# A change to a kernel

A Trainium2 kernel in raw Bass. Each change is traced through the code before it is run; then its result is given, and at the end why.

## The inputs

From the reference program:

~~~python
D_MODEL = 2048
BATCH = 1
SEQ = 256
DEPTH = 1
DEC_BATCH = 8
DEC_SEQ = 4
PAST_LEN = 2048
PAGE_SIZE = 128
D_MIX = D_MODEL
D_MLSTM = D_MIX // 2
N_HEADS = 4
HEAD_DIM = D_MLSTM // N_HEADS
D_CONV = D_MIX - D_MLSTM
CONV_WIDTH = 31
D_FF = 5632
CHUNK = 64
EPS = 1e-6
FFN_RES = 0.5
D_IN = 4 * D_MLSTM + 2 * D_CONV + 2 * N_HEADS
kernel_name = "hymba_mlstm_conformerconv_macaron_step"
_drawn_inputs = setup_inputs
def setup_inputs(seed: int = 0) -> dict:
    key = jax.random.key(seed)
    ks = iter(jax.random.split(key, 40))
    nrm = lambda shape, s: jax.random.normal(next(ks), shape, jnp.float32) * s
    gain = lambda shape: 1.0 + nrm(shape, 0.05)
    Lr = DEPTH
    b_f = jnp.broadcast_to(jnp.linspace(3.0, 6.0, N_HEADS, dtype=jnp.float32), (Lr, N_HEADS)) + nrm((Lr, N_HEADS), 0.01)
    return {
        "x_prompt": nrm((BATCH, SEQ, D_MODEL), 1.0),
        "x_sample": nrm((DEC_BATCH, DEC_SEQ, D_MODEL), 1.0),
        "state_mlstm_C": nrm((Lr, DEC_BATCH, N_HEADS, HEAD_DIM, HEAD_DIM), 0.1),
        "state_mlstm_n": nrm((Lr, DEC_BATCH, N_HEADS, HEAD_DIM), 0.1),
        "state_mlstm_m": nrm((Lr, DEC_BATCH, N_HEADS), 1.0),
        "state_conv": nrm((Lr, DEC_BATCH, CONV_WIDTH - 1, D_CONV), 0.5),
        "g_ffn1_pre": gain((Lr, D_MODEL)),
        "w_ffn1_gate": nrm((Lr, D_MODEL, D_FF), D_MODEL ** -0.5),
        "w_ffn1_up": nrm((Lr, D_MODEL, D_FF), D_MODEL ** -0.5),
        "w_ffn1_down": nrm((Lr, D_FF, D_MODEL), D_FF ** -0.5),
        "g_ffn1_post": gain((Lr, D_MODEL)),
        "g_mix_pre": gain((Lr, D_MODEL)),
        "w_in": nrm((Lr, D_MODEL, D_IN), D_MODEL ** -0.5),
        "b_igate": nrm((Lr, N_HEADS), 0.1),
        "b_fgate": b_f,
        "w_dw": nrm((Lr, CONV_WIDTH, D_CONV), CONV_WIDTH ** -0.5),
        "b_dw": nrm((Lr, D_CONV), 0.02),
        "g_conv_ln": gain((Lr, D_CONV)),
        "b_conv_ln": nrm((Lr, D_CONV), 0.02),
        "w_out": nrm((Lr, D_MIX, D_MODEL), D_MIX ** -0.5),
        "g_mix_post": gain((Lr, D_MODEL)),
        "g_ffn2_pre": gain((Lr, D_MODEL)),
        "w_ffn2_gate": nrm((Lr, D_MODEL, D_FF), D_MODEL ** -0.5),
        "w_ffn2_up": nrm((Lr, D_MODEL, D_FF), D_MODEL ** -0.5),
        "w_ffn2_down": nrm((Lr, D_FF, D_MODEL), D_FF ** -0.5),
        "g_ffn2_post": gain((Lr, D_MODEL)),
    }
def setup_inputs(seed=0):
    import zlib
    import numpy as np
    out = dict(_drawn_inputs(seed))
    spreads = {}
    factors = {'b_dw': 3.473, 'b_conv_ln': 7.614, 'g_ffn2_post': 3.455}
    for name, (base, spread) in spreads.items():
        noise = np.random.default_rng([zlib.crc32(name.encode()), seed]).standard_normal(out[name].shape)
        drawn = base * np.exp(spread * noise) if base else spread * noise
        out[name] = __import__('jax').numpy.asarray(drawn.astype(out[name].dtype))
    for name, factor in factors.items():
        out[name] = (out[name] * factor).astype(out[name].dtype)
    return out
~~~

## The kernel

This version passes the check below. Parts that the changes do not touch are left out, as marked.

~~~python
from contextlib import ExitStack
import concourse.bass as bass
import concourse.mybir as mybir
import numpy as np
F32 = mybir.dt.float32
F32R = mybir.dt.float32r
ALU = mybir.AluOpType
ACT = mybir.ActivationFunctionType
AX_X = mybir.AxisListType.X
P = 128
D_MODEL = 2048
D_FF = 5632
SEQ = 256
NB, NT = 8, 4
NS = NB * NT
TOK = SEQ + NS
H, DH = 4, 256
DC = DH // P
# ... lines 19 to 25 left out
CH = 8
# ... lines 27 to 39 left out
PIECES = FFN2_P + FFN_PIECES
# ... lines 41 to 46 left out
R_BM, R_EM, R_GK, R_WI, ROWS = 0, TOK, 2 * TOK, 3 * TOK, 3 * TOK + NS
PADT = 1 + SEQ + NB * (1 + NT)
UP_W = HIST + SEQ + NB * (HIST + NT)
NEW_C = HIST * (1 + NB)
def at(base, per, i):
    return base if i is None else i * per + base
class Chain:
    def __init__(self, eng, sem):
        self.eng, self.sem, self.base, self.k, self.i, self.per = eng, sem, 0, 0, None, 0
    def link(self, ins):
        ins.then_inc(self.sem, 1)
        self.k += 1
        self.eng.wait_ge(self.sem, at(self.base + self.k, self.per, self.i))
    def enter(self, i, per):
        self.base, self.k, self.i, self.per = self.base + self.k, 0, i, per
    def leave(self, times):
        assert self.k == self.per, (self.k, self.per)
        self.base, self.k, self.i, self.per = self.base + self.per * times, 0, None, 0
def hybrid_layer_kernel(nc, stream, x_in, vecs, gate_vec, c_in, n_in, conv_in,
                        y_out, cp_out, np_out, cs_out, ns_out, m_out, conv_out):
    with ExitStack() as ctx:
        def sb(name, shape, dt=F32):
            return ctx.enter_context(nc.sbuf_tensor(name, shape, dt))
        def sem(name):
            return ctx.enter_context(nc.semaphore(name))
# ... lines 72 to 78 left out
        ident = sb("ident", [P, P])
        rstd = sb("rstd", [P, TOK])
        rpost = sb("rpost", [P, TOK])
        ssq = sb("ssq", [P, TOK])
        sq = sb("sq", [P, 2, TOK])
        scr = sb("scr", [P, 7, TOK])
        arena = [-(-nc.sbuf_base // 32) * 32]
        pad_bytes = -(-4 * PADT // 32) * 32
        def place(name, shape, dt=F32, where=None):
            t = nc.alloc_sbuf_tensor_at(name, shape, dt, offset=where if where is not None else arena[0])
            if where is None:
                arena[0] += -(-4 * int(np.prod(shape[1:])) // 32) * 32
            return t
        xl = place("xl", [P, XC, TOK], F32R)
        mix_at = arena[0]
        hh = place("hh", [P, FF_HALVES[0], TOK], F32R)
        hl = place("hl", [P, FF_HALVES[0], TOK], F32R)
        y_at = arena[0]
        y = place("y", [P, XC, TOK])
        y_end = arena[0]
        assert arena[0] <= nc.sbuf_usable_end, arena
        arena[0] = mix_at
        mh = place("mh", [P, D_MLSTM // P, TOK], F32R)
        ml = place("ml", [P, D_MLSTM // P, TOK], F32R)
        qkvo = place("qkvo", [P, 4, DC, TOK])
        yc = place("yc", [P, CC, TOK])
        c_at = arena[0]
        C = place("C", [P, NB, DC, DH])
# ... lines 107 to 112 left out
        cpr = place("cpr", [P, DC, DH])
        rows = place("rows", [H, ROWS])
        rowc = place("rowc", [H, TOK])
        bc = place("bc", [P, ROWS])
        vtok = place("vtok", [P, 2, DH])
        ktg = place("ktg", [P, 2, DH])
# ... lines 119 to 125 stand in the diff
        newc = place("newc", [P, 2, NEW_C])
        wcur = place("wcur", [P, 2, TAPS])
        bcur = place("bcur", [P, 2])
        ysum = sq[:, 0, :]
        sel = place("sel", [H, P])
        colc = place("colc", [P, 4])
        cols = place("cols", [NS, 2])
        gkm = place("gkm", [NS, NB])
        mask = place("mask", [NS, NB])
        gv = place("gv", [H, 2 + NB])
        n0 = place("n0", [P, H, DC, NB])
# ... lines 137 to 147 stand in the diff
        landed = [sem(f"piece_landed{s}") for s in range(SLOTS)]
        x_landed = [sem(f"x_landed{c}") for c in range(4)]
        vec_landed, small_landed = sem("vec_landed"), sem("small_landed")
        hi_ready = sem("hi_ready")
        lo_ready = [sem("lo_ready_even"), sem("lo_ready_odd")]
        piece_done = sem("piece_done")
        tile_evicted = sem("tile_evicted")
        consts_ready = sem("consts_ready")
        x_hi, x_ready, x_new = sem("x_hi"), sem("x_ready"), sem("x_new")
        sq_ready, ssq_added, ssq_clear = sem("sq_ready"), sem("ssq_added"), sem("ssq_clear")
        norm_sum, norm_var, norm_sd = sem("norm_sum"), sem("norm_var"), sem("norm_sd")
        sig_ready, gated, h_f32, h_hi, h_ready = (sem("sig_ready"), sem("gated"), sem("h_f32"),
                                                  sem("h_hi"), sem("h_ready"))
        dve_chain, act_chain, pool_chain = sem("dve_chain"), sem("act_chain"), sem("pool_chain")
        pads_ready, az_ready, e_ready, e1_ready, ln_ready = (sem("pads_ready"), sem("az_ready"), sem("e_ready"),
                                                             sem("e1_ready"), sem("ln_ready"))
        args_ready, rows_ready, m_ready = sem("args_ready"), sem("rows_ready"), sem("m_ready")
        sel_ready, rowsT_done, bc_ready, col_ready = (sem("sel_ready"), sem("rowsT_done"), sem("bc_ready"),
                                                      sem("col_ready"))
        hist_landed, hist_ready, sigb_ready, u_ready = (sem("hist_landed"), sem("hist_ready"),
# ... lines 168 to 175 stand in the diff
        osig_ready, hm_ready, hm_hi, mix_ready, kg_ready, kg_read = (
            sem("osig_ready"), sem("hm_ready"), sem("hm_hi"), sem("mix_ready"), sem("kg_ready"), sem("kg_read"))
        c_landed, stored, out_stored, small_stored = (sem("c_landed"), sem("c_stored"), sem("out_stored"),
                                                      sem("small_stored"))
        ln_sum, ln_mu, ln_cent, ln_sq, ln_sqsum, ln_var, ln_sd = (
            sem("ln_sum"), sem("ln_mu"), sem("ln_cent"), sem("ln_sq"), sem("ln_sqsum"), sem("ln_var"), sem("ln_sd"))
        ln_yn, ln_z, ln_sig, ln_silu, ln_hi, conv_ready = (
            sem("ln_yn"), sem("ln_z"), sem("ln_sig"), sem("ln_silu"), sem("ln_hi"), sem("conv_ready"))
        nn_ready = sem("nn_ready")
# ... lines 185 to 188 left out
        def padded(row, k):
            if k == 0:
                return row[:, 1:1 + SEQ]
            return row[:, 1 + SEQ:PADT].rearrange("h (b t) -> h b t", b=NB)[:, :, 1:1 + NT]
        def resets(row):
            return row[:, 1 + SEQ:PADT].rearrange("h (b t) -> h b t", b=NB)[:, :, 0:1]
        def compact(row, k):
# ... lines 196 to 201 stand in the diff
            return upad[:, j, HIST + SEQ:UP_W].rearrange("p (b w) -> p b w", b=NB)[:, :, off:off + n]
        @block.sync
        def _(sp):
            sp.dma_start(vec[:, :], vecs).then_inc(vec_landed, 16)
            for c in range(0, XC, 4):
# ... lines 207 to 223 left out
        def _(pe):
# ... lines 225 to 229 left out
            def multiply(T, g, j, k, mov_hi, mov_lo, first, last):
# ... lines 231 to 235 left out
                return pe.matmul(out, wl, mov_hi[:, k, :], start=False, stop=last)
            def project(T, g, tper, gper, i, x_from=None):
                tile_start(T, tper, i)
                for n in range(XC // CH):
                    piece_start(g + n, gper, i)
                    for j in range(CH):
# ... lines 242 to 244 left out
                        last = multiply(T, g + n, j, k, xh, xl, k == 0, k == XC - 1)
                    last.then_inc(piece_done, 1)
            def column_sums(n, out, src):
                pe.matmul(out, ones[:, :], src, start=True, stop=True).then_inc(norm_sum, 1)
            def down(T, g, per_tile, tiles, n_chunks, tper, gper, i, h_from):
                for f in range(tiles * n_chunks):
# ... lines 251 to 256 left out
                    last = multiply(T + t, g + f // CH, f % CH, k, hh, hl, k == 0, k == n_chunks - 1)
                    if f % CH == CH - 1:
                        last.then_inc(piece_done, 1)
# ... lines 260 to 285 left out
            def broadcast_rows(h):
# ... lines 287 to 291 left out
                half = ROWS // 2
                pe.matmul(bank[5][:, 0:half], sel[:, :], rows[:, 0:half], start=True, stop=True).then_inc(rowsT_done, 1)
                pe.matmul(bank[6][:, 0:half], sel[:, :], rows[:, half:ROWS], start=True, stop=True).then_inc(rowsT_done, 1)
                I4 = ident[0:H, 0:H]
# ... lines 296 to 298 left out
                pe.transpose(bank[4][0:NS, 16:20], rowc[:, SEQ:TOK], I4)
                pe.transpose(bank[4][0:NS, 20:24], rows[:, R_GK + SEQ:R_GK + TOK], I4).then_inc(rowsT_done, 1)
            def to_token_major(h):
                pe.wait_ge(tile_evicted, at(HEAD_T + 8, HEAD_TILES, h))
                for j, src in enumerate((2, 1)):
                    for c in range(DC):
                        mm = pe.transpose(bank[7][0:NS, (2 * j + c) * P:(2 * j + c + 1) * P],
                                          qkvo[:, src, c, SEQ:TOK], ident[:, :])
                mm.then_inc(tr_done, 1)
                pe.wait_ge(bc_ready, at(2, 2, h))
                for b, src in ((5, 2), (6, 1)):
                    for t in range(2):
                        for c in range(DC):
                            mm = pe.transpose(bank[b][:, (2 * t + c) * P:(2 * t + c + 1) * P],
                                              qkvo[:, src, c, t * P:(t + 1) * P], ident[:, :])
                    mm.then_inc(tr_done, 1)
# ... lines 315 to 330 stand in the diff
                    out = bank[5 + b % 2]
                    for c in range(DC):
                        if b < NB:
                            mm = pe.matmul(out[:, c * DH:(c + 1) * DH], ksm[:, b, c * P:(c + 1) * P], vs[:, :],
                                           start=True, stop=True)
                        else:
                            for t in range(2):
                                mm = pe.matmul(out[:, c * DH:(c + 1) * DH], ktg[:, t, c * P:(c + 1) * P],
                                               vtok[:, t, :], start=(t == 0), stop=(t == 1))
                    mm.then_inc(cu_done, 1)
            def scores(h):
                pe.wait_ge(col_ready, at(1, 1, h))
                k, q = qkvo[:, 1, :, :], qkvo[:, 0, :, :]
                for lo, n, s, m, l in ((0, SEQ, 0, P, 0), (SEQ, P, P, P, P), (SEQ + P, NS, SEQ, NS, SEQ)):
                    for c in range(DC):
                        mm = pe.matmul(bank[4][0:m, lo:lo + n], k[:, c, s:s + m], q[:, c, l:l + n],
                                       start=(c == 0), stop=(c == DC - 1))
                mm.then_inc(sc_done, 1)
            def attend(h):
                pe.wait_ge(st_ready, at(1, 1, h))
                pe.wait_ge(qc_evicted, at(1, 1, h))
                out = bank[7]
                pe.matmul(out[:, 0:SEQ], ones[:, :], st[:, 0:SEQ], start=True, stop=False, skip_group_check=True)
                pe.matmul(out[:, P:SEQ], ones[:, :], st[:, SEQ:SEQ + P], start=False, stop=True, skip_group_check=True)
                pe.matmul(out[:, SEQ:TOK], ones[0:NS, :], st[0:NS, SEQ + P:SEQ + P + NS],
                          start=False, stop=False, skip_group_check=True)
                for c in range(DC):
                    mm = pe.matmul(out[:, SEQ:TOK], ones[:, :], qwn[:, c, :], start=False, stop=(c == DC - 1),
                                   skip_group_check=True)
                mm.then_inc(num_done, 1)
                pe.wait_ge(cu_evicted, at(NB + 1, NB + 1, h))
                for e in range(DC):
                    out = bank[5 + e]
                    pe.matmul(out[:, 0:SEQ], vtok[:, 0, e * P:(e + 1) * P], st[:, 0:SEQ], start=True, stop=False,
                              skip_group_check=True)
# ... lines 366 to 371 stand in the diff
                    project(HEAD_T + q, HEAD_P + 2 * q, HEAD_TILES, 2 * HEAD_TILES, h)
                    if q == 4:
                        broadcast_rows(h)
                    if q == 8:
# ... lines 376 to 382 left out
            def out_half(T, g, q, lo, i, conv_from=None):
                piece_start(g, 8, i)
                for j in range(CH):
                    if lo:
                        if conv_from is not None:
                            pe.wait_ge(conv_ready, conv_from + j + 1)
                        last = multiply_conv(T, g, j)
                    else:
                        last = multiply(T, g, j, j, mh, ml, j == 0, False)
                last.then_inc(piece_done, 1)
# ... lines 393 to 400 left out
            pe.wait_ge(st_ready, H)
            pe.matmul(bank[4][:, 0:TOK], ones[:, :], ysum, start=True, stop=True).then_inc(ln_sum, 1)
            pe.wait_ge(mix_ready, 2 * H)
            for q in range(4):
# ... lines 405 to 411 stand in the diff
                    mm.then_inc(ln_sqsum, 1)
            for q in range(4):
                out_half(OUT_T + q, OUT_P + 4 + q, q, True, None, 0 if q == 0 else None)
            with pe.Fori(1, XC // 4) as i:
# ... lines 416 to 426 left out
        def _(act):
            def split_hi(g, per=0, i=None):
# ... lines 429 to 433 left out
                act.activation(whi[:, g % SLOTS, :], raw[:, g % SLOTS, :], ACT.Copy).then_inc(hi_ready, 1)
            def square(src, n):
                if n >= 2:
                    act.wait_ge(ssq_added, n - 1)
                act.activation(sq[:, n % 2, :], src, ACT.Square).then_inc(sq_ready, 1)
            def norm_root(k, scale):
                act.wait_ge(norm_var, k + 1)
                act.activation(scr[:, 6, :], scr[:, 5, :], ACT.Sqrt, scale=scale).then_inc(norm_sd, 1)
            def x_operands(pre, n_new, n_sq):
                for c in range(XC):
# ... lines 444 to 447 left out
                    act.activation(xh[:, c, :], x[:, c, :], ACT.Copy, scale=gain(pre, c)).then_inc(x_hi, 1)
                    square(x[:, c, :], n_sq + c)
            def ffn(g, T, f_from, sq_from, norm_at):
                for half, n in enumerate(FF_HALVES):
                    def body(i, first):
                        for jj in range(2):
# ... lines 454 to 465 left out
                            act.activation(hh[:, jj if i is None else i * 2 + jj, :], scr[:, 4, :], ACT.Copy)\
# ... lines 467 to 475 left out
                    last = g + per * loops == PIECES
                    with act.Fori(0, loops - last) as i:
                        down_body(g, T, tiles, n, per, i, half, sq_from, 0)
                    if last:
# ... lines 480 to 482 left out
            def down_body(g, T, tiles, n, per, i, half, sq_from, d0):
                t = 0
                for p in range(per):
                    split_hi(g + p + LOOK, per, i)
                    if (p + 1) * CH >= (t + 1) * n:
                        if half == 1:
                            act.wait_ge(tile_evicted, at(T + t + 1, tiles, i))
                            act.wait_ge(ssq_added, at(sq_from + t - 1, tiles, i))
                            act.activation(sq[:, (sq_from + t) % 2, :], y[:, at(d0 + t, tiles, i), :],
# ... lines 492 to 504 left out
            act.activation(scr[0:H, 3, :], scr[0:H, 2, :], ACT.Exp, scale=-1.0).then_inc(e_ready, 1)
# ... lines 506 to 508 left out
            for k in range(2):
                act.activation(compact(rows[:, R_EM:R_EM + TOK], k), padded(mrun, k), ACT.Exp, scale=-1.0)\
                   .then_inc(rows_ready, 1)
            act.activation(rows[:, R_GK:R_GK + TOK], scr[0:H, 6, :], ACT.Exp).then_inc(rows_ready, 1)
            act.activation(rows[:, R_WI:ROWS], scr[0:H, 0, 0:NS], ACT.Exp).then_inc(rows_ready, 1)
            act.wait_ge(m_ready, 1)
            act.dma_start(m_out[:, 0:NT], mout[:, 0:NT]).then_inc(stored, 16)
            act.dma_start(m_out[:, NT:1 + NB], mout[:, NT:1 + NB]).then_inc(stored, 16)
            with act.Fori(0, H) as h:
                for q in range(HEAD_TILES):
# ... lines 519 to 526 left out
                    if q == 1:
                        act.wait_ge(hist_landed, at(16, 16, h))
                        for j in range(2):
                            act.activation(up_dec(j, HIST), hist[:, j, :].rearrange("p (b w) -> p b w", b=NB),
                                           ACT.Copy).then_inc(hist_ready, 1)
                    if q in (2, 4):
# ... lines 533 to 535 left out
                        act.activation(newc[:, j, 0:HIST], up_prompt(j, HIST, SEQ), ACT.Copy)
                        act.activation(newc[:, j, HIST:NEW_C].rearrange("p (b w) -> p b w", b=NB),
                                       up_dec(j, HIST, NT), ACT.Copy).then_inc(newc_ready, 1)
                    if q == 3:
                        act.dma_start(C[:, :, :, :], c_in[h]).then_inc(c_landed, 16)
                    if q == 4:
                        act.wait_ge(newc_ready, at(2, 2, h))
                        act.dma_start(conv_out[h], newc[:, :, :]).then_inc(stored, 16)
                        for k in range(2):
                            act.wait_ge(rowsT_done, at(k + 1, 3, h))
                            half = ROWS // 2
                            act.activation(bc[:, k * half:(k + 1) * half], bank[5 + k][:, 0:half], ACT.Copy)\
                               .then_inc(bc_ready, 1)
                    if q == 5:
                        act.wait_ge(bc_ready, at(2, 2, h))
                        act.wait_ge(col_ready, at(1, 1, h))
                        act.activation(wt[:, 0:SEQ], bc[:, R_BM:R_BM + SEQ], ACT.Exp, bias=colc[:, 0:1])
# ... lines 553 to 563 stand in the diff
                        act.wait_ge(cu_evicted, at(NB + 1, NB + 1, h))
                        act.dma_start(cs_out[h], C[:, :, :, :]).then_inc(stored, 16)
                        act.dma_start(cp_out[h], cpr[:, :, :]).then_inc(stored, 16)
            split_hi(OUT_P + 3)
            for c in range(CC):
# ... lines 569 to 573 left out
            for c in range(CC):
# ... lines 575 to 577 left out
                act.activation(sg8[:, c, :], yc[:, c, :], ACT.Sigmoid, scale=vec[:, V_GLN + c:V_GLN + c + 1],
                               bias=vec[:, V_BLN + c:V_BLN + c + 1]).then_inc(ln_sig, 1)
            for c in range(CC):
                act.wait_ge(ln_silu, c + 1)
                act.activation(xh[:, c, :], yc[:, c, :], ACT.Copy).then_inc(ln_hi, 1)
            for p in range(5, 7):
                split_hi(OUT_P + p)
            def out_body(i, i0):
                for p in range(8):
                    if i is not None or p >= 4:
                        split_hi(OUT_P + p + LOOK + 8 * i0, 8, i)
                    if p >= 4:
# ... lines 590 to 593 left out
                        act.activation(sq[:, n % 2, :], y[:, at(t + 4 * i0, 4, i), :], ACT.Square).then_inc(sq_ready, 1)
# ... lines 595 to 602 left out
        def _(dve):
            chain = Chain(dve, dve_chain)
            link = chain.link
# ... lines 606 to 611 left out
            def norm_factor(k, out):
                dve.wait_ge(norm_sum, k + 1)
                dve.tensor_scalar(scr[:, 5, :], bank[4][:, 0:TOK], 1.0 / D_MODEL, EPS, ALU.mult, ALU.add)\
                   .then_inc(norm_var, 1)
                dve.wait_ge(norm_sd, k + 1)
                link(dve.reciprocal(out[:, :], scr[:, 6, :]))
            def x_lo(pre, c, n_x):
                dve.wait_ge(x_hi, n_x + c + 1)
                dve.scalar_tensor_tensor(out=xl[:, c, :], in0=x[:, c, :], scalar=gain(pre, c),
                                         in1=xh[:, c, :].bitcast(F32), op0=ALU.mult, op1=ALU.subtract)\
                   .then_inc(x_ready, 1)
            def residual(post, pre, n_x, n_new):
                for c in range(XC + 1):
                    if c < XC:
                        link(dve.tensor_tensor(scr[:, c % 2, :], y[:, c, :], rpost[:, :], ALU.mult))
                        dve.scalar_tensor_tensor(out=x[:, c, :], in0=scr[:, c % 2, :], scalar=gain(post, c),
                                                 in1=x[:, c, :], op0=ALU.mult, op1=ALU.add).then_inc(x_new, 1)
                    if c and pre:
                        x_lo(pre, c - 1, n_x)
            def evict_scaled(T, tper, i, out, k=None):
                src = bank[T % 4][:, 0:TOK]
                if k is None:
                    ins = dve.tensor_tensor(out, src, rstd[:, :], ALU.mult)
                else:
                    ins = dve.scalar_tensor_tensor(out=out, in0=src, scalar=k, in1=rstd[:, :], op0=ALU.mult,
                                                   op1=ALU.mult)
                ins.then_inc(tile_evicted, 1)
                dve.wait_ge(tile_evicted, at(T + 1, tper, i))
            def ffn(g, T, f_from, norm_at):
                for half, n in enumerate(FF_HALVES):
                    def body(i, first):
                        for jj in range(2):
# ... lines 644 to 653 left out
                            dve.tensor_tensor(scr[:, 4, :], scr[:, 5 + jj, :], scr[:, 3, :], ALU.mult).then_inc(h_f32, 1)
# ... lines 655 to 674 left out
            def down_body(g, T, tiles, n, per, i, half, d0):
                t = 0
                for p in range(per):
                    split_lo(g + p + LOOK, per, i)
                    if (p + 1) * CH >= (t + 1) * n:
# ... lines 680 to 684 left out
                        else:
                            ins = dve.tensor_tensor(out, src, out, ALU.add)
# ... lines 687 to 694 left out
            norm_factor(1, rpost)
# ... lines 696 to 701 left out
            dve.tensor_tensor(g_in, gates[0:H, 0:TOK], rstd[0:H, :], ALU.mult)
            dve.tensor_tensor(g_f, gates[32:32 + H, 0:TOK], rstd[32:32 + H, :], ALU.mult).then_inc(tile_evicted, 1)
# ... lines 704 to 706 left out
            dve.tensor_scalar(g_in, g_in, gv[:, 0:1], None, ALU.add)
            link(dve.tensor_scalar(g_f, g_f, gv[:, 1:2], None, ALU.add))
            dve.scalar_tensor_tensor(out=g_az, in0=g_f, scalar=-1.0, in1=g_f, op0=ALU.mult, op1=ALU.max)\
               .then_inc(az_ready, 1)
            dve.wait_ge(e_ready, 1)
            dve.tensor_scalar(g_e, g_e, 1.0, None, ALU.add).then_inc(e1_ready, 1)
# ... lines 713 to 716 left out
            link(dve.scalar_tensor_tensor(out=g_lf, in0=g_f, scalar=0.0, in1=g_ln, op0=ALU.min, op1=ALU.subtract))
            for k in range(2):
                dve.tensor_copy(padded(lfb, k), compact(g_lf, k))
                last = dve.tensor_copy(padded(lfm, k), compact(g_lf, k))
            link(last)
            dve.tensor_tensor_scan(bsum[:, :], one[:, :], lfb[:, :], 0.0, ALU.mult, ALU.add)
            link(dve.tensor_tensor_scan(mrun[:, :], lfm[:, :], igp[:, :], 0.0, ALU.add, ALU.max))
            for k in range(2):
                dve.tensor_tensor(compact(rows[:, R_BM:R_BM + TOK], k), padded(bsum, k), padded(mrun, k), ALU.subtract)
                last = dve.tensor_tensor(compact(rowc[:, :], k), padded(igp, k), padded(bsum, k), ALU.subtract)
            link(last)
            dve.tensor_scalar(g_arg[:, 0:SEQ], rowc[:, 0:SEQ], rows[:, SEQ - 1:SEQ], None, ALU.add)
            bm_dec = compact(rows[:, R_BM:R_BM + TOK], 1)
            dve.tensor_tensor(compact(g_arg, 1), compact(rowc[:, :], 1),
                              bm_dec[:, :, NT - 1:NT].broadcast_to([H, NB, NT]), ALU.add)
            m0 = gv[:, 2:2 + NB].rearrange("h (b t) -> h b t", t=1)
            dve.tensor_tensor(g_in[:, 0:NS].rearrange("h (b t) -> h b t", b=NB), bm_dec,
                              m0.broadcast_to([H, NB, NT]), ALU.add).then_inc(args_ready, 1)
            dve.tensor_copy(mout[:, 0:1], mrun[:, SEQ:SEQ + 1])
            dve.tensor_copy(mout[:, 1:1 + NB].rearrange("h (b t) -> h b t", t=1),
                            padded(mrun, 1)[:, :, NT - 1:NT]).then_inc(m_ready, 1)
            def conv_taps(j, a, b):
                acc_p = scr[:, 3, 0:SEQ]
                acc_d = scr[:, 3, SEQ:TOK].rearrange("p (b t) -> p b t", b=NB)
                for k in range(a, b):
                    w = wcur[:, j, k:k + 1]
                    if k == 0:
                        dve.tensor_scalar(acc_p, up_prompt(j, SEQ), w, bcur[:, j:j + 1], ALU.mult, ALU.add)
                        ins = dve.tensor_scalar(acc_d, up_dec(j, NT), w, bcur[:, j:j + 1], ALU.mult, ALU.add)
                    else:
                        dve.scalar_tensor_tensor(out=acc_p, in0=up_prompt(j, SEQ, k), scalar=w, in1=acc_p,
                                                 op0=ALU.mult, op1=ALU.add)
# ... lines 749 to 755 stand in the diff
                for q in range(HEAD_TILES):
                    split_lo(HEAD_P + 2 * q + 4, 2 * HEAD_TILES, h)
                    dve.wait_ge(piece_done, at(HEAD_P + 2 * q + 2, 2 * HEAD_TILES, h))
                    T = HEAD_T + q
                    if q == 0:
# ... lines 761 to 764 left out
                        dve.tensor_scalar(sel[:, :], ones[0:H, :], ident[0:H, bass.ds(h, 1)], None,
                                          ALU.mult).then_inc(sel_ready, 1)
# ... lines 767 to 776 left out
                    elif q in (4, 5):
                        evict_scaled(T, HEAD_TILES, h, k_[:, q - 4, :], DH ** -0.5)
                        conv_taps(0, 16 + 8 * (q - 4), min(24 + 8 * (q - 4), TAPS))
                        if q == 4:
                            dve.wait_ge(rowsT_done, at(3, 3, h))
                            dve.tensor_copy(colc[:, :].rearrange("p (k o) -> p k o", o=1),
                                            bank[4][:, 0:4 * H].rearrange("p (k h) -> p k h", h=H)[:, :, bass.ds(h, 1)])
                            dve.tensor_copy(cols[:, :].rearrange("p (k o) -> p k o", o=1),
# ... lines 785 to 791 stand in the diff
                    elif q in (6, 7):
                        evict_scaled(T, HEAD_TILES, h, v_[:, q - 6, :])
                        dve.wait_ge(u_ready, at(2, 2, h))
                        conv_taps(1, 8 * (q - 6), 8 * (q - 5))
# ... lines 796 to 833 stand in the diff
                            if b < NB:
                                Cb = C[:, b, :, :].rearrange("p c e -> p (c e)")
                                g_st = bc[:, R_WI + b * NT + NT - 1:R_WI + (b + 1) * NT]
                                dve.scalar_tensor_tensor(out=Cb, in0=Cb, scalar=g_st, in1=src, op0=ALU.mult,
                                                         op1=ALU.add).then_inc(cu_evicted, 1)
# ... lines 839 to 845 left out
                        dve.tensor_tensor(st[:, 0:n], bank[4][:, 0:n], wt[:, 0:n], ALU.mult)
                        dve.tensor_tensor(st[0:NS, n:n + NS], bank[4][0:NS, n:n + NS], wt[0:NS, n:n + NS],
                                          ALU.mult).then_inc(st_ready, 1)
# ... lines 849 to 851 left out
                    else:
                        evict_scaled(T, HEAD_TILES, h, scr[:, 1, :])
                        dve.wait_ge(kg_ready, at(1, 1, h))
                        dve.tensor_reduce(nnp[:, bass.ds(h, 1), :].rearrange("p o c -> p (o c)"),
                                          scr[:, 5:7, 0:SEQ], AX_X, ALU.add)
                        link(dve.tensor_reduce(nred[:, :, :].rearrange("p c b -> p (c b)"),
                                               scr[:, 5:7, SEQ:TOK].rearrange("p c (b t) -> p c b t", b=NB), AX_X,
                                               ALU.add))
                        g_st = bc[:, R_WI:ROWS].rearrange("p (b t) -> p b t", b=NB)[:, :, NT - 1:NT]
                        for c in range(DC):
                            last = dve.tensor_tensor(scr[:, 2, c * NB:(c + 1) * NB],
                                                     n0[:, bass.ds(h, 1), c, :].rearrange("p o b -> p (o b)"),
                                                     g_st.rearrange("p b t -> p (b t)"), ALU.mult)
                        link(last)
                        dve.tensor_tensor(nns[:, bass.ds(h, 1), :, :].rearrange("p o c b -> p (o c b)"),
# ... lines 867 to 886 stand in the diff
                                              mh[:, h * DC + e, :].bitcast(F32), ALU.subtract).then_inc(mix_ready, 1)
            chain.leave(H)
            dve.wait_ge(ln_sum, 1)
            link(dve.tensor_scalar(scr[:, 0, :], bank[4][:, 0:TOK], 1.0 / D_CONV, None, ALU.mult))
# ... lines 891 to 893 left out
            dve.tensor_scalar(scr[:, 5, :], bank[5][:, 0:TOK], 1.0 / D_CONV, EPS, ALU.mult, ALU.add)\
               .then_inc(ln_var, 1)
            dve.wait_ge(ln_sd, 1)
            link(dve.reciprocal(scr[:, 1, :], scr[:, 6, :]))
            for c in range(CC):
                dve.tensor_tensor(yc[:, c, :], yc[:, c, :], scr[:, 1, :], ALU.mult).then_inc(ln_yn, 1)
                dve.wait_ge(ln_yn, c + 1)
                dve.tensor_scalar(sq8[:, c, :], yc[:, c, :], vec[:, V_GLN + c:V_GLN + c + 1],
                                  vec[:, V_BLN + c:V_BLN + c + 1], ALU.mult, ALU.add).then_inc(ln_z, 1)
# ... lines 903 to 920 left out
            norm_factor(3, rpost)
# ... lines 922 to 924 left out
            norm_factor(5, rpost)
            residual("g_ffn2_post", None, 0, 2 * XC)
        @block.gpsimd
        def _(pool):
# ... lines 929 to 939 left out
            def add_sq(n, per=0, i=None):
                pool.wait_ge(sq_ready, at(n + 1, per, i))
                pool.tensor_tensor(ssq[:, :], ssq[:, :], sq[:, n % 2, :], ALU.add).then_inc(ssq_added, 1)
                pool.wait_ge(ssq_added, at(n + 1, per, i))
            def ffn(g, T, f_from, sq_from, norm_at):
                for half, n in enumerate(FF_HALVES):
                    with pool.Fori(0, n // 2) as i:
                        for jj in range(2):
# ... lines 948 to 950 left out
                            pool.tensor_tensor(scr[:, 5 + jj, :], scr[:, jj, :], scr[:, 2, :], ALU.mult).then_inc(gated, 1)
# ... lines 952 to 971 left out
            pool.memset(ident[:, :], 0.0).then_inc(pool_chain, 1)
            pool.memset(ones[:, :], 1.0)
            pool.wait_ge(pool_chain, 1)
            pool.affine_select(out=ident[:, :], in_=ident[:, :], compare_op=ALU.not_equal, fill=1.0, base=0,
# ... lines 976 to 988 left out
            pool.memset(mask[:, :], 1.0)
# ... lines 990 to 995 left out
            pool.affine_select(out=mask[:, :], in_=mask[:, :], compare_op=ALU.is_ge, fill=0.0, base=0,
                               pattern=[[-NT, NB]], channel_multiplier=1).then_inc(pool_chain, 1)
            pool.wait_ge(pool_chain, 2)
            pool.affine_select(out=mask[:, :], in_=mask[:, :], compare_op=ALU.is_ge, fill=0.0, base=NT - 1,
                               pattern=[[NT, NB]], channel_multiplier=-1).then_inc(pads_ready, 1)
# ... lines 1001 to 1006 stand in the diff
                for q in range(HEAD_TILES):
                    split_lo(HEAD_P + 2 * q + 3, 2 * HEAD_TILES, h)
                    if q in (1, 3):
                        j = q // 2
                        pool.wait_ge(sigb_ready, at(j + 1, 2, h))
                        pool.wait_ge(hist_ready, at(2, 2, h))
                        pool.tensor_tensor(up_prompt(j, SEQ, HIST), scr[:, 0, 0:SEQ], scr[:, 2, 0:SEQ], ALU.mult)
                        pool.tensor_tensor(up_dec(j, NT, HIST),
                                           scr[:, 0, SEQ:TOK].rearrange("p (b t) -> p b t", b=NB),
                                           scr[:, 2, SEQ:TOK].rearrange("p (b t) -> p b t", b=NB), ALU.mult)\
                            .then_inc(u_ready, 1)
                    if q == 6:
# ... lines 1019 to 1021 left out
                        pool.tensor_tensor(scr[:, 5, :], qkvo[:, 1, 0, :], bc[:, R_GK:R_GK + TOK], ALU.mult)
# ... lines 1023 to 1025 left out
                        dec = wt[0:NS, SEQ + P:SEQ + P + NS].rearrange("p (b t) -> p b t", b=NB)
                        pool.affine_select(out=dec, in_=dec, compare_op=ALU.is_ge, fill=0.0, base=0,
                                           pattern=[[NT, NB], [1, NT]], channel_multiplier=-1).then_inc(pool_chain, 1)
                        pool.wait_ge(pool_chain, at(3, 1, h))
                        pool.tensor_tensor(scr[:, 6, :], qkvo[:, 1, 1, :], bc[:, R_GK:R_GK + TOK], ALU.mult)\
                            .then_inc(kg_ready, 1)
                        pool.affine_select(out=dec, in_=dec, compare_op=ALU.is_ge, fill=0.0, base=0,
                                           pattern=[[-NT, NB], [0, NT]], channel_multiplier=1).then_inc(w_ready, 1)
                    if q in (6, 10):
                        j = 0 if q == 6 else 1
                        pool.wait_ge(conv_done, at(j + 1, 2, h))
                        pool.tensor_tensor(ysum, ysum, yc[:, h * 2 + j, :], ALU.add).then_inc(ysum_added, 1)
# ... lines 1038 to 1044 stand in the diff
            pool.wait_ge(nn_ready, H)
            pool.dma_start(ns_out, nns[:, :, :, :]).then_inc(small_stored, 16)
            pool.dma_start(np_out, nnp[:, :, :]).then_inc(small_stored, 16)
            split_lo(OUT_P + 3)
            for c in range(CC):
                pool.wait_ge(ln_sig, c + 1)
                pool.wait_ge(ln_z, c + 1)
                pool.tensor_tensor(yc[:, c, :], sq8[:, c, :], sg8[:, c, :], ALU.mult).then_inc(ln_silu, 1)
# ... lines 1053 to 1082 left out
def kernel(**inputs):
# ... lines 1084 to 1093 left out
    for h in range(H):
        for c in range(2):
            tiles += [a0 + 2 * h + c, b0 + 2 * h + c]
        for base in (k0, v0, q0, o0):
            tiles += [base + DC * h, base + DC * h + 1]
# ... lines 1099 to 1106 left out
    assert len(stream) == PIECES
# ... lines 1108 to 1112 left out
    x_in = np.concatenate([_feature_major(a["x_prompt"][0]), _feature_major(a["x_sample"].reshape(NS, D_MODEL))], axis=2)
    gate_vec = np.concatenate([a["b_igate"].T, a["b_fgate"].T, a["state_mlstm_m"][0].T], axis=1)
    c_in = a["state_mlstm_C"][0].reshape(NB, H, DC, P, DH).transpose(1, 3, 0, 2, 4)
    n_in = a["state_mlstm_n"][0].reshape(NB, H, DC, P).transpose(3, 1, 2, 0)
# ... lines 1117 to 1138 left out
~~~

## The check

Each version is built for the chip and then run in the instruction-level simulator with its race detector on. The run must end, and the outputs must be finite and agree with the reference within bounds. A version can fail by a data race, a semaphore race, a deadlock, NaN or inf, wrong values, a read of memory that it has not written, or a refusal by the build. The simulator fills memory that was never written with NaN and refuses most reads of bytes that still belong to an earlier tile.

## Change 1, to the kernel above

~~~diff
--- before.py
+++ after.py
@@ -119,7 +119,6 @@
         vs = place("vs", [NS, DH])
         ksm = place("ksm", [NS, NB, DH])
         wt = place("wt", [P, SEQ + P + NS])
-        ks = place("ks", [NS, DH], F32, arena[0])
         st = place("st", [P, SEQ + P + NS])
         upad = place("upad", [P, 2, UP_W])
         hist = place("hist", [P, 2, NB * HIST])
@@ -137,11 +136,11 @@
         nns = place("nns", [P, H, DC, NB])
         nnp = place("nnp", [P, H, DC])
         nred = place("nred", [P, DC, NB])
-        qw = place("qw", [P, DC, NS])
         qwn = place("qwn", [P, DC, NS])
-        qcs = place("qcs", [P, DC, NS])
+        qct = place("qct", [NS, DH])
         mout = place("mout", [H, 1 + NB])
         assert arena[0] <= nc.sbuf_usable_end, (arena, nc.sbuf_usable_end)
+        print('FREE', nc.sbuf_usable_end-arena[0])
         sq8 = qkvo[:, :, :, :].rearrange("p a b t -> p (a b) t")
         sg8 = C[:, :, :, :].rearrange("p b c e -> p (b c e)")[:, 0:CC * TOK].rearrange("p (c t) -> p c t", c=CC)
         bank = [ctx.enter_context(nc.psum_tensor(f"bank{i}", [P, 512], F32)) for i in range(8)]
@@ -168,8 +167,8 @@
                                                         sem("sigb_ready"), sem("u_ready"))
         newc_ready, conv_done, ysum_added = sem("newc_ready"), sem("conv_done"), sem("ysum_added")
         w_exp, w_ready = sem("w_exp"), sem("w_ready")
-        tr_done, tr_evicted, ksm_ready, qw_ready = (sem("tr_done"), sem("tr_evicted"), sem("ksm_ready"),
-                                                    sem("qw_ready"))
+        tr_done, tr_evicted, gkm_ready, qw_ready, den_ready = (
+            sem("tr_done"), sem("tr_evicted"), sem("gkm_ready"), sem("qw_ready"), sem("den_ready"))
         qc_done, qc_evicted, cu_done, cu_evicted = (sem("qc_done"), sem("qc_evicted"), sem("cu_done"),
                                                     sem("cu_evicted"))
         sc_done, st_ready, num_done, hm_num = sem("sc_done"), sem("st_ready"), sem("num_done"), sem("hm_num")
@@ -196,6 +195,9 @@
             if k == 0:
                 return row[:, 0:SEQ]
             return row[:, SEQ:TOK].rearrange("h (b t) -> h b t", b=NB)
+        assert NB * (NS + NT) <= TOK and DC == 2
+        qm = (sq[:, 1, 0:NB * (NS + NT)], rpost[:, 0:NB * (NS + NT)])
+        qw = [q.rearrange("p (b w) -> p b w", b=NB)[:, :, 0:NT] for q in qm]
         def up_prompt(j, n, off=0):
             return upad[:, j, off:off + n]
         def up_dec(j, n, off=0):
@@ -315,16 +317,13 @@
             def query_memory(h):
                 pe.wait_ge(c_landed, at(16, 16, h))
                 pe.wait_ge(qw_ready, at(1, 1, h))
-                pe.wait_ge(tr_evicted, at(3, 3, h))
-                for e in range(DC):
-                    for b in range(NB):
-                        for c in range(DC):
-                            mm = pe.matmul(bank[7][:, e * NS + b * NT:e * NS + (b + 1) * NT],
-                                           C[:, b, c, e * P:(e + 1) * P], qw[:, c, b * NT:(b + 1) * NT],
-                                           start=(c == 0), stop=(c == DC - 1))
+                pe.wait_ge(tr_evicted, at(2, 2, h))
+                for b in range(NB):
+                    for c in range(DC):
+                        mm = pe.matmul(bank[7][0:NS, 0:DH], qm[c][:, b * NS:(b + 1) * NS], C[:, b, c, :],
+                                       start=(b + c == 0), stop=(b + c == NB + DC - 2))
                 mm.then_inc(qc_done, 1)
             def update_memory(h):
-                pe.wait_ge(ksm_ready, at(1, 1, h))
                 for b in range(NB + 1):
                     if b >= 2:
                         pe.wait_ge(cu_evicted, at(b - 1, NB + 1, h))
@@ -366,6 +365,8 @@
                     pe.matmul(out[:, P:SEQ], vtok[:, 1, e * P:(e + 1) * P], st[:, SEQ:SEQ + P], start=False,
                               stop=True, skip_group_check=True)
                     pe.matmul(out[:, SEQ:TOK], vs[:, e * P:(e + 1) * P], st[0:NS, SEQ + P:SEQ + P + NS],
+                              start=False, stop=False, skip_group_check=True)
+                    pe.matmul(out[:, SEQ:TOK], qct[:, e * P:(e + 1) * P], ident[0:NS, 0:NS],
                               start=False, stop=True, skip_group_check=True).then_inc(num_done, 1)
             with pe.Fori(0, H) as h:
                 for q in range(HEAD_TILES):
@@ -405,7 +406,7 @@
                 tile_start(OUT_T + q, 0, None)
                 out_half(OUT_T + q, OUT_P + q, q, False, None)
                 if q == 0:
-                    pe.wait_ge(hm_num, 3 * H)
+                    pe.wait_ge(hm_num, 2 * H)
                     for c in range(CC):
                         pe.wait_ge(ln_sq, c + 1)
                         mm = pe.matmul(bank[5][:, 0:TOK], ones[:, :], sq8[:, c, :], start=(c == 0), stop=(c == CC - 1))
@@ -553,11 +554,31 @@
                         act.activation(wt[:, SEQ:SEQ + P], bc[:, R_BM + P:R_BM + SEQ], ACT.Exp, bias=colc[:, 1:2])
                         act.activation(wt[0:NS, SEQ + P:SEQ + P + NS], bc[0:NS, R_BM + SEQ:R_BM + TOK], ACT.Exp,
                                        bias=cols[:, 0:1]).then_inc(w_exp, 1)
+                    if q == 8:
+                        act.wait_ge(tr_done, at(1, 3, h))
+                        act.activation(vs[:, :], bank[7][0:NS, 0:DH], ACT.Copy)
+                        act.wait_ge(gkm_ready, at(1, 1, h))
+                        for b in range(NB):
+                            last = act.activation(ksm[:, b, :], bank[7][0:NS, DH:2 * DH], ACT.Copy,
+                                                  scale=gkm[:, b:b + 1])
+                        last.then_inc(tr_evicted, 1)
+                    if q == 9:
+                        act.wait_ge(tr_done, at(3, 3, h))
+                        act.activation(vtok[:, :, :].rearrange("p t e -> p (t e)"), bank[5][:, :], ACT.Copy)
+                        for t in range(2):
+                            last = act.activation(ktg[:, t, :], bank[6][:, t * DH:(t + 1) * DH], ACT.Copy,
+                                                  scale=colc[:, 2 + t:3 + t])
+                        last.then_inc(tr_evicted, 1)
                     if q in (10, 11):
                         o = q - 10
                         act.wait_ge(tile_evicted, at(HEAD_T + q + 1, HEAD_TILES, h))
                         act.activation(qkvo[:, 3, o, :], scr[:, o, :], ACT.Sigmoid).then_inc(osig_ready, 1)
+                    if q == 10:
+                        act.wait_ge(qc_done, at(1, 1, h))
+                        act.activation(qct[:, :], bank[7][0:NS, 0:DH], ACT.Copy).then_inc(qc_evicted, 1)
                     if q == 11:
+                        act.wait_ge(num_done, at(1, 3, h))
+                        act.activation(scr[:, 2, :], bank[7][:, 0:TOK], ACT.Abs).then_inc(den_ready, 1)
                         for e in range(DC):
                             act.wait_ge(hm_ready, at(e + 1, 2, h))
                             act.activation(mh[:, h * DC + e, :], scr[:, 4 + e, :], ACT.Copy).then_inc(hm_hi, 1)
@@ -749,7 +770,7 @@
                         ins = dve.scalar_tensor_tensor(out=acc_d, in0=up_dec(j, NT, k), scalar=w, in1=acc_d,
                                                        op0=ALU.mult, op1=ALU.add)
                     link(ins)
-            HEAD_LINKS = 72
+            HEAD_LINKS = 67
             with dve.Fori(0, H) as h:
                 chain.enter(h, HEAD_LINKS)
                 k_, v_ = qkvo[:, 1, :, :], qkvo[:, 2, :, :]
@@ -785,7 +806,8 @@
                                             bank[4][0:NS, 4 * H:6 * H].rearrange("p (k h) -> p k h", h=H)
                                             [:, :, bass.ds(h, 1)]).then_inc(col_ready, 1)
                             dve.wait_ge(col_ready, at(1, 1, h))
-                            dve.tensor_scalar(gkm[:, :], mask[:, :], cols[:, 1:2], None, ALU.mult)
+                            dve.tensor_scalar(gkm[:, :], mask[:, :], cols[:, 1:2], None, ALU.mult)\
+                                .then_inc(gkm_ready, 1)
                         else:
                             dve.tensor_copy(yc[:, h * 2, :], scr[:, 3, :]).then_inc(conv_done, 1)
                             dve.wait_ge(conv_done, at(1, 2, h))
@@ -796,38 +818,24 @@
                     elif q in (8, 9):
                         evict_scaled(T, HEAD_TILES, h, qkvo[:, 0, q - 8, :])
                         if q == 8:
-                            dve.wait_ge(tr_done, at(1, 3, h))
-                            dve.tensor_copy(vs[:, :], bank[7][0:NS, 0:DH])
-                            dve.tensor_copy(ks[:, :], bank[7][0:NS, DH:2 * DH]).then_inc(tr_evicted, 1)
-                            dve.wait_ge(tr_done, at(2, 3, h))
-                            dve.tensor_copy(vtok[:, :, :].rearrange("p t e -> p (t e)"), bank[5][:, :])\
-                               .then_inc(tr_evicted, 1)
-                            dve.wait_ge(tr_done, at(3, 3, h))
-                            dve.tensor_scalar(ktg[:, 0, :], bank[6][:, 0:DH], colc[:, 2:3], None, ALU.mult)
-                            dve.tensor_scalar(ktg[:, 1, :], bank[6][:, DH:2 * DH], colc[:, 3:4], None, ALU.mult)\
-                               .then_inc(tr_evicted, 1)
-                            dve.wait_ge(tr_evicted, at(3, 3, h))
-                            for b in range(NB):
-                                last = dve.tensor_scalar(ksm[:, b, :], ks[:, :], gkm[:, b:b + 1], None, ALU.mult)
-                            last.then_inc(ksm_ready, 1)
                             conv_taps(1, 16, 20)
                         else:
                             dve.wait_ge(bc_ready, at(2, 2, h))
-                            wi = bc[:, R_WI:ROWS].rearrange("p (o t) -> p o t", o=1).broadcast_to([P, DC, NS])
-                            link(dve.tensor_tensor(qw[:, :, :], qkvo[:, 0, :, SEQ:TOK], wi, ALU.mult))
+                            wi = bc[:, R_WI:ROWS].rearrange("p (b t) -> p b t", b=NB)
+                            for c in range(DC):
+                                last = dve.tensor_tensor(
+                                    qw[c], qkvo[:, 0, c, SEQ:TOK].rearrange("p (b t) -> p b t", b=NB), wi, ALU.mult)
+                            link(last)
                             for c in range(DC):
                                 last = dve.tensor_tensor(
                                     qwn[:, c, :].rearrange("p (b t) -> p b t", b=NB),
-                                    qw[:, c, :].rearrange("p (b t) -> p b t", b=NB),
+                                    qw[c],
                                     n0[:, bass.ds(h, 1), c, :].rearrange("p o b -> p b o").broadcast_to([P, NB, NT]),
                                     ALU.mult)
                             last.then_inc(qw_ready, 1)
                             conv_taps(1, 20, 26)
                     elif q == 10:
                         evict_scaled(T, HEAD_TILES, h, scr[:, 0, :])
-                        dve.wait_ge(qc_done, at(1, 1, h))
-                        dve.tensor_copy(qcs[:, :, :].rearrange("p c t -> p (c t)"), bank[7][:, 0:DC * NS])\
-                           .then_inc(qc_evicted, 1)
                         for b in range(NB + 1):
                             dve.wait_ge(cu_done, at(b + 1, NB + 1, h))
                             src = bank[5 + b % 2][:, :]
@@ -867,20 +875,13 @@
                                           scr[:, 2, 0:DC * NB], nred[:, :, :].rearrange("p c b -> p (c b)"), ALU.add)\
                            .then_inc(nn_ready, 1)
                         dve.wait_ge(nn_ready, at(1, 1, h))
-                        dve.wait_ge(num_done, at(1, 3, h))
-                        link(dve.tensor_copy(scr[:, 2, :], bank[7][:, 0:TOK]))
-                        link(dve.scalar_tensor_tensor(out=scr[:, 2, :], in0=scr[:, 2, :], scalar=-1.0,
-                                                      in1=scr[:, 2, :], op0=ALU.mult, op1=ALU.max))
+                        dve.wait_ge(den_ready, at(1, 1, h))
                         link(dve.tensor_tensor(scr[:, 2, :], scr[:, 2, :], bc[:, R_EM:R_EM + TOK], ALU.max))
-                        dve.reciprocal(scr[:, 2, :], scr[:, 2, :]).then_inc(hm_num, 1)
+                        link(dve.reciprocal(scr[:, 2, :], scr[:, 2, :]))
                         for e in range(DC):
                             dve.wait_ge(num_done, at(e + 2, 3, h))
-                            dve.wait_ge(hm_num, at(e + 1, 3, h))
-                            link(dve.tensor_copy(scr[:, 4 + e, :], bank[5 + e][:, 0:TOK]))
-                            link(dve.tensor_tensor(scr[:, 4 + e, SEQ:TOK], scr[:, 4 + e, SEQ:TOK], qcs[:, e, :],
-                                                   ALU.add))
-                            dve.tensor_tensor(scr[:, 4 + e, :], scr[:, 4 + e, :], scr[:, 2, :], ALU.mult)\
-                               .then_inc(hm_num, 1)
+                            dve.tensor_tensor(scr[:, 4 + e, :], bank[5 + e][:, 0:TOK], scr[:, 2, :], ALU.mult)\
+                                .then_inc(hm_num, 1)
                         for e in range(DC):
                             dve.wait_ge(hm_hi, at(e + 1, 2, h))
                             dve.tensor_tensor(ml[:, h * DC + e, :], scr[:, 4 + e, :],
@@ -1001,6 +1002,8 @@
             for c in range(XC):
                 add_sq(2 * XC + c)
             pool.memset(ysum, 0.0)
+            for q in qm:
+                pool.memset(q, 0.0)
             split_lo(GATE_P + 3)
             clear_ssq(3)
             with pool.Fori(0, H) as h:
@@ -1038,7 +1041,7 @@
                         pool.wait_ge(ysum_added, at(j + 1, 2, h))
                     if q == 11:
                         for e in range(DC):
-                            pool.wait_ge(hm_num, at(e + 2, 3, h))
+                            pool.wait_ge(hm_num, at(e + 1, 2, h))
                             pool.wait_ge(osig_ready, at(e + 1, 2, h))
                             pool.tensor_tensor(scr[:, 4 + e, :], scr[:, 4 + e, :], qkvo[:, 3, e, :], ALU.mult)\
                                 .then_inc(hm_ready, 1)
~~~

### Trace

1. Hunks, in order.
- `ks` is removed. `qw` and `qcs` (256 B per partition each) are removed and `qct` [32, 256] (1024 B) is added, with a print: net +512 B.
- Semaphore `ksm_ready` gives way to `gkm_ready`, and `den_ready` is new.
- `qm` views `sq[:, 1, 0:288]` and `rpost[:, 0:288]`. `qw` is its strided view.
- PE `query_memory` now writes `bank[7][0:32, 0:256]` and waits `tr_evicted` 2 per head. `update_memory` loses its wait.
- `attend` adds a `qct` matmul through `ident`. The `hm_num` target is 2 per head.
- ScalarE takes over the evictions of banks 5, 6 and 7 at q 8, 9 and 10, and the `Abs` into `scr[:, 2, :]` at q 11.
- DVE drops those parts, and `HEAD_LINKS` goes from 72 to 67.
- Pool memsets `qm` and waits `hm_num` at 2 per head.

2. Layout of `qm`. NB*(NS+NT) = 8*36 = 288 = TOK, so the assert holds. `qw[c]` puts query (b, t) at 36b + t = 32b + (4b + t). Block b spans 32b to 32b+31. For b=0 the columns are 0..3, for b=3 they are 108..111 (12..15 in the block), and for b=7 they are 252..255 (28..31 in the block). Each block holds its own tokens in their own rows and zeros elsewhere. The sum over b and c gives out[token, e], the transpose of the earlier result. `start` is true only at b=c=0, and `stop` only at 7+1 = 8 = NB+DC-2. The output is 32 partitions by 256 fp32, within one bank.

3. Is anything live in `rpost` or `sq[:, 1]` when Pool clears them? The last `add_sq(2*XC + 15)` reads slot 1 and waits `ssq_added`. `residual` links its `rpost` multiply before `x_new`. ScalarE's wait on `x_new` before squaring is in left-out lines, so that leg is not fully printed. DVE writes `qw` at q 9 after waiting `u_ready`, which Pool raises at q 1 and 3, after the memsets. Each Q7 core takes its share of instructions in order, and completion needs all eight cores, so the memset has finished by then. `qw_ready` then covers PE.

4. Some later writers of these bytes: ScalarE squares into `sq[:, 1]` in the output phase after its q 10 wait on `qc_done`. DVE writes `qw` in head h+1 after waiting `num_done` in head h, which PE raises after its `qm` and `qwn` reads. The Trainium skill's TensorE page says matmuls complete in program order, so those reads are closed.

5. `update_memory` lost `ksm_ready`. Could it run before ScalarE fills `ksm`, `vtok` and `ktg`? The PE call lines are left out. In the old code DVE waited `qc_done` before any `cu_evicted`, while `update_memory` waits `cu_evicted` from b=2; update first would have deadlocked. So query precedes update, and its `tr_evicted` wait at 2 covers ScalarE's q 8 group (`vs`, `ksm`) and q 9 group (`vtok`, `ktg`). The same order protects `C`: `cu_done` comes from a PE matmul behind every query matmul.

6. Inputs of the ScalarE evictions: `gkm` is covered by `gkm_ready`, and `colc` by the `col_ready` wait at q 5. At h+1, `vs`, `ksm`, `vtok`, `ktg` and `qct` are rewritten after ScalarE waited `hm_ready`. That follows Pool's wait on `hm_num` and DVE's on `num_done` 3, past all PE readers. DVE rewrites `gkm` after `den_ready` of the head before, hence after ScalarE's q 8 reads.

7. Deadlock? ScalarE waits `tr_done` 1 at q 8 and 3 at q 9. PE needs the q 7 tile evicted and `bc_ready` 2, raised by ScalarE at q 4. `qc_done` needs `qw_ready` from DVE q 9 and `tr_evicted` 2 from ScalarE q 9, both earlier. `num_done` 1 needs `st_ready` (DVE q 10) and `qc_evicted` (ScalarE q 10). No cycle shows in these lines.

8. `attend`: `qct[:, e*P:(e+1)*P]` transposed times a 32x32 identity adds [128, 32] onto columns 256..287 of bank 5+e, in the group whose first matmul starts it. `qct` is covered by the `qc_evicted` wait. The values match the old `qcs` add.

9. Chain count: the old tail linked copy, negate-max, max, and 2*2 for e, which is 7. The new tail links max and reciprocal, which is 2. In q 9 there is one link before and after. 72 - 5 = 67 agrees. `hm_num` now rises twice per head; Pool waits 2h+e+1 and PE waits 8, consistent.

10. The moved write of `scr[:, 2, :]`. Formerly DVE wrote it after `dve.wait_ge(nn_ready, at(1, 1, h))`. Now ScalarE at q 11 does `act.wait_ge(num_done, at(1, 3, h))` and then `act.activation(scr[:, 2, :], bank[7][:, 0:TOK], ACT.Abs)`. Who else uses that row at q 11? DVE writes `scr[:, 2, c * NB:(c + 1) * NB]`, columns 0..15, links, then reads `scr[:, 2, 0:DC * NB]` for `nns`. Does any wait put those before the `Abs`?

11. Following the edges at h=0. ScalarE's q 11 sigmoid waits `tile_evicted` of tile 11, raised by DVE's `evict_scaled`, the first thing in that branch. `num_done` 1 comes from PE after `st_ready` 1 (DVE q 10) and `qc_evicted` 1 (ScalarE q 10). None follows DVE's q 11 reductions or its `scr[:, 2, ...]` products. The increment after those is `nn_ready`, whose printed waits are DVE's own and Pool's after the head loop; neither ScalarE nor `attend` waits on it. In the other direction, DVE waits `den_ready` only after the `nns` add. So DVE's write and read of columns 0..15 and ScalarE's write of columns 0..287 are unordered, for every h.

12. Could timing hide it? DVE must still wait `kg_ready` and do two reductions over `scr[:, 5:7]` before touching row 2, while PE needs only a few matmuls for `num_done` 1. An `Abs` between product and read would corrupt `nns`; one before the product would lose 16 denominators. No edge picks an order, so a detector of unordered accesses has a pair in either case.

13. Weighing: layout, counts, bank groups and the waits moved to ScalarE close on printed lines. The 512 B growth is small and its total cannot be formed. The fault met first is the unordered use of `scr[:, 2, 0:16]` by ScalarE and DVE at q 11, present in every head. Wrong values are only a possible consequence. A data race report is expected.

Verdict before the run: it fails with a data race (chance of passing: 5 in 100).

### Result

The version failed with a data race.

~~~text
RaceCondition: Single-core race (core 0)
WRITE(scr) without proper synchronization with prior op WRITE(scr) which is Activation instruction #504, but this WRITE is only synchronized with Activation instructions through #502.
Prior Instruction I-5630 : ACT Activation wait:S[num_done]>=R[Activation_tmp_5509] out=[dt.float32@scr_set+576:[[2016, 128], [1, 288]]] in=[dt.float32@bank7_set:[[512, 128], [1, 288]], 0, 1, 0] func=ActivationFunctionType.Abs  update:S[den_ready]++1
Current Instruction I-7589 : DVE TensorTensor wait:S[dve_chain]>=R[DVE_tmp_7586] out=[dt.float32@scr_set+576:[[2016, 128], [1, 8]]] in=[dt.float32@n0_85_set:R[DVE_tmp_7438][[64, 128], [1, 8]], dt.float32@bc_67_set+867:[[896, 128], [4, 8]]] op=AluOpType.mult 
~~~

## Trying a fix

Step 11 found this fault. The prior write, I-5630, is ScalarE's `Abs` onto 288 columns at `scr_set+576`, which is `scr[:, 2, :]`. The current one, I-7589, is DVE's 8-column product there, ordered only through Activation #502, not #504. A repair must put the `Abs` after the `nns` add that raises `nn_ready`.

~~~diff
--- before.py
+++ after.py
@@ -578,4 +578,5 @@
                         act.activation(qct[:, :], bank[7][0:NS, 0:DH], ACT.Copy).then_inc(qc_evicted, 1)
                     if q == 11:
+                        act.wait_ge(nn_ready, at(1, 1, h))
                         act.wait_ge(num_done, at(1, 3, h))
                         act.activation(scr[:, 2, :], bank[7][:, 0:TOK], ACT.Abs).then_inc(den_ready, 1)
~~~

`nn_ready` rises once per head, on the add that reads the products after their `link`, so the `Abs` follows both uses of columns 0..15. The next increment comes after DVE's `den_ready` wait, hence after the new wait. No printed wait before `nn_ready` needs the `Abs`, so no cycle shows, and `HEAD_LINKS` is untouched. The remaining risk is a hidden fault in later heads or in the left-out lines that touch `rpost` and `sq`. Chance of passing: 87 in 100.

The patched version passed the check.

The pass confirms that the wait orders the `Abs` after the `nns` add and that no count or cycle broke in the simulator; the patched version was not run on a chip. It cures the fault with the one missing edge. The sentence before the run that a repair must put the `Abs` after the `nns` add is too strict: giving the products or the `Abs` bytes of their own would also remove this pair. It gives up the overlap of the `Abs` with DVE's q 11 reductions, products and add. `HEAD_LINKS` and the rest of the change stay, and the printed lines show no second place to mend.

## Why change 1 failed

The deciding rule is in the Trainium skill's architecture page: engines run in parallel, and unsynchronised access to the same memory is a real hazard. Before the change DVE itself made the later write of row 2, after `dve.wait_ge(nn_ready, at(1, 1, h))`, so program order and that wait protected it. On a chip `nns` or up to 16 denominator columns could be corrupted (not run).

The trace in hindsight. The verdict was right, by the true cause. Step 11 decided it, after step 10 noticed that the write of row 2 had changed engine. Recounted: 36 × 7 = 252, 72 − 5 = 67 and +512 B of buffers all hold. Step 12 expected a report in either order; the message shows the case with the `Abs` first. Step 5 inferred the call order of query and update from the old waits, since the calls are left out, and step 3 left one ScalarE leg unprinted. The patched version keeps the masked-query layout, the moved evictions and `HEAD_LINKS` at 67, so the doubts on those are settled for the simulator.

To carry over. When a write to a shared scratch row moves to another engine, list every other user of those bytes, in the same phase, in other phases and in the next iteration, and find what orders each against the moved write; the old engine's program order and its own waits no longer cover it by themselves.
